# A change to a kernel

A Trainium2 kernel in Tile for eight cores. Each change is traced through the code before it is run; then its result is given, and at the end why.

## The inputs

From the reference program:

~~~python
D_MODEL = 2048
BATCH = 1
SEQ = 256
DEPTH = 2
GRID_W = 64
CTX_LEN = 256
N_MIXERS = 3
HEAD_DIM = 128
N_HEADS = D_MODEL // HEAD_DIM
N_KV_HEADS = 4
GQA_GROUP = N_HEADS // N_KV_HEADS
Q_BLOCK = 128
ROPE_THETA = 10000.0
D_FF = -(-8 * D_MODEL // (3 * 256)) * 256
HYENA_EMB = 33
HYENA_ORDER = 64
HYENA_FAST_DECAY = 0.3
HYENA_SLOW_DECAY = 1.5
HYENA_TARGET = 1e-2
N_MOD = 6
NORM_EPS = 1e-6
F32 = jnp.float32
kernel_name = 'hybrid_hyena_shortconv_gqa_dit_trunk'
_drawn_inputs = setup_float32
def setup_float32(seed: int = 0) -> dict:
    key = jax.random.key(0)
    n_a = len(range(0, DEPTH, N_MIXERS))
    n_b = len(range(1, DEPTH, N_MIXERS))
    n_c = len(range(2, DEPTH, N_MIXERS))
    keys = iter(jax.random.split(key, 40))
    def nrm(shape, scale):
        return jax.random.normal(next(keys), shape, F32) * scale
    d, f = D_MODEL, D_FF
    qkv_cols = (N_HEADS + 2 * N_KV_HEADS) * HEAD_DIM
    return {
        'x': nrm((BATCH, SEQ, d), 1.0),
        'c': nrm((BATCH, d), 1.0),
        'ctx': nrm((BATCH, CTX_LEN, d), 1.0),
        'c_ctx': nrm((d,), 1.0),
        'norm1_g': 1.0 + nrm((DEPTH, d), 0.02),
        'norm2_g': 1.0 + nrm((DEPTH, d), 0.02),
        'w_mod': nrm((DEPTH, d, N_MOD * d), 0.5 * d ** -0.5),
        'b_mod': nrm((DEPTH, N_MOD * d), 0.02),
        'ffn_w_gate': nrm((DEPTH, d, f), d ** -0.5),
        'ffn_w_up': nrm((DEPTH, d, f), d ** -0.5),
        'ffn_w_down': nrm((DEPTH, f, d), f ** -0.5),
        'hy_w_in': nrm((n_a, d, 3 * d), d ** -0.5),
        'hy_b_in': nrm((n_a, 3 * d), 0.02),
        'hy_short_w': nrm((n_a, 3, 3 * d), 3 ** -0.5),
        'hy_short_b': nrm((n_a, 3 * d), 0.02),
        'hy_f_w1': nrm((n_a, HYENA_EMB, HYENA_ORDER), HYENA_EMB ** -0.5),
        'hy_f_b1': nrm((n_a, HYENA_ORDER), 0.1),
        'hy_f_w2': nrm((n_a, HYENA_ORDER, HYENA_ORDER), HYENA_ORDER ** -0.5),
        'hy_f_b2': nrm((n_a, HYENA_ORDER), 0.1),
        'hy_f_w3': nrm((n_a, HYENA_ORDER, HYENA_ORDER), HYENA_ORDER ** -0.5),
        'hy_f_b3': nrm((n_a, HYENA_ORDER), 0.1),
        'hy_f_w4': nrm((n_a, HYENA_ORDER, 2 * d), 0.01),
        'hy_f_freq': 1.0 + nrm((n_a, HYENA_ORDER), 0.02),
        'hy_skip': nrm((n_a, d), 1.0),
        'hy_w_out': nrm((n_a, d, d), d ** -0.5),
        'hy_b_out': nrm((n_a, d), 0.02),
        'sc_w_in': nrm((n_b, d, 3 * d), d ** -0.5),
        'sc_conv_w': nrm((n_b, 3, d), 3 ** -0.5),
        'sc_w_out': nrm((n_b, d, d), d ** -0.5),
        'at_w_qkv': nrm((n_c, d, qkv_cols), d ** -0.5),
        'at_q_g': 1.0 + nrm((n_c, HEAD_DIM), 0.02),
        'at_k_g': 1.0 + nrm((n_c, HEAD_DIM), 0.02),
        'at_w_o': nrm((n_c, d, d), d ** -0.5),
        'final_g': 1.0 + nrm((d,), 0.02),
    }
def setup_float32(seed=0):
    import zlib
    import numpy as np
    out = dict(_drawn_inputs(seed))
    spreads = {}
    factors = {'norm1_g': 2.882,
     'norm2_g': 6.739,
     'hy_b_in': 3.446,
     'hy_short_b': 3.93,
     'hy_f_b1': 3.921,
     'hy_f_b2': 3.534,
     'hy_f_b3': 2.883,
     'hy_f_freq': 8.0,
     'hy_b_out': 45.847,
     'final_g': 8.09}
    for name, (base, spread) in spreads.items():
        noise = np.random.default_rng([zlib.crc32(name.encode()), seed]).standard_normal(out[name].shape)
        drawn = base * np.exp(spread * noise) if base else spread * noise
        out[name] = jnp.asarray(drawn.astype(out[name].dtype))
    for name, factor in factors.items():
        out[name] = (out[name] * factor).astype(out[name].dtype)
    return out
def setup_inputs():
    return {k: jnp.asarray(v).astype(jnp.bfloat16) for k, v in setup_float32(0).items()}
~~~

## The kernel

This version passes the check below. Parts that the changes do not touch are left out, as marked.

~~~python
import math
import ml_dtypes
import numpy as np
import concourse.bass as bass
import concourse.tile as tile
from concourse import mybir
BF = mybir.dt.bfloat16
F32 = mybir.dt.float32
I32 = mybir.dt.int32
ACT = mybir.ActivationFunctionType
ALU = mybir.AluOpType
AX = mybir.AxisListType
ALL = ("core_a", "core_b", "hbm")
D = 2048
T = 256
FS = 704
EPS = 1e-6
GROUP = [list(range(8))]
V_BMOD, V_N1, V_N2, V_BIN, V_SW, V_SB, V_SKIP, V_BOUT, V_SCW, V_FG = (
    0, 12, 14, 16, 19, 28, 31, 32, 33, 36)
NV = 37
def input_shard_spec():
# ... lines 23 to 34 left out
def _consts():
# ... lines 36 to 39 left out
    C = np.cos(ang)
    S = np.sin(ang)
# ... lines 42 to 53 left out
    decay = np.exp(-t * np.abs(deltas)[None, :]).astype(np.float32)
    b = lambda a: np.ascontiguousarray(a).astype(ml_dtypes.bfloat16)
    return dict(fwd=b(fwd), wf=wf, zT=np.ascontiguousarray(z.T), decay=b(decay),
                idb=b(np.eye(128)), idf=np.eye(128, dtype=np.float32))
def chunk(t0, n, pieces=None):
    st = n + 2 + (n % 2)
    pieces = pieces or [(t0, n)]
    return dict(t0=t0, n=n, st=st, pieces=pieces, L=2 * st + 2 * len(pieces))
def kernel(tc, ins, outs):
    nc = tc.nc
    with tc.manual_schedule(engines={mybir.EngineType.PE, mybir.EngineType.SP, mybir.EngineType.Pool}):
        _body(tc, nc, ins, outs[0])
def _body(tc, nc, ins, out):
    v_, s_, t_ = nc.vector, nc.scalar, nc.tensor
    cst = {k: nc.inline_tensor(a, name=f"c_{k}") for k, a in _consts().items()}
    pools = []
    def open_pool(cm):
        pools.append(cm)
        return cm.__enter__()
    one = open_pool(tc.sbuf_pool(name="one", bufs=1))
# ... lines 74 to 78 left out
    def bank(shape=None, dt=F32):
        return pm.tile(shape or [128, 512], dt, name="mm", tag="mm")
    def misc(shape=None, dt=F32):
        return px.tile(shape or [128, 512], dt, name="ms", tag="ms")
    wdma, held = [], []
    def load(dst, src, depth=4):
        i = nc.sync.dma_start(out=dst, in_=src)
        if held:
            tc.add_manual_dep(
                i.ins, held.pop().ins.name,
                mybir.DependencyInfo(mybir.DependencyClass.Sync, mybir.DependencyReason.DATA), reason="message first")
        if len(wdma) >= depth:
            tc.add_manual_dep(
                i.ins, wdma[-depth].ins.name,
                mybir.DependencyInfo(mybir.DependencyClass.Sync, mybir.DependencyReason.DATA),
                reason="throttle")
        wdma.append(i)
        return i
    hA = w8p.tile([128, 4096], BF, name="w8", tag="w8")
    hB = w8p.tile([128, 4096], BF, name="w8", tag="w8")
    xtok = w8p.tile([128, 4096], BF, name="w8", tag="w8")[:].rearrange("p (a c) -> p a c", a=2)
    nc.sync.dma_start(out=xtok[:, 0, :], in_=ins["x"][0, 0:128, :])
    pid = nc.sync.partition_id()
    def cols(ap, k):
        return ap[:, bass.ds(pid * 256 + k * D, 256)] if k is not None else ap[:, bass.ds(pid * 256, 256)]
    g_ = nc.gpsimd
    c_row = one.tile([16, 128], BF, name="c_row")
    s_.dma_start(out=c_row[:], in_=ins["c"].rearrange("o (k p) -> (o k) p", p=128))
    idb = one.tile([128, 128], BF, name="idb")
    s_.dma_start(out=idb[:], in_=cst["idb"][:, :])
    vr0 = one.tile([16, 256], BF, name="vr0")
# ... lines 110 to 113 left out
    wf = one.tile([128, 2], F32, name="wf")
    nc.gpsimd.dma_start(out=wf[:], in_=cst["wf"][:, :])
    x_tm = hB[:, 2048:2560].rearrange("p (a c) -> p a c", a=2)
    vrow = one.tile([NV - 16, 256], BF, name="vrow")
    def slot():
        return w8p.tile([128, 4096], BF, name="w8", tag="w8")
    wm, w_in, w_out, w_gu, w_dn = {}, {}, {}, {}, {}
    def load_cols(store, key, src, k):
        store[key] = v = slot()[:].rearrange("p (kt c) -> p kt c", c=256)
        s2 = src.rearrange("(kt p) c -> p kt c", p=128)
        for h in range(4):
            sl = s2[:, 4 * h:4 * h + 4, :]
            load(v[:, 4 * h:4 * h + 4, :], sl if k is None else sl[:, :, bass.ds(pid * 256 + k * D, 256)])
            yield
    def load_mod(l, k):
        yield from load_cols(wm, (l, k), ins["w_mod"][l], k)
    def load_in(l, k):
        yield from load_cols(w_in, (l, k), ins["hy_w_in" if l == 0 else "sc_w_in"][0], k)
    def load_out(l):
        yield from load_cols(w_out, l, ins["hy_w_out" if l == 0 else "sc_w_out"][0], None)
    def load_gu(l, gi):
        g = ins["ffn_w_gate"][l].rearrange("(kt p) c -> p kt c", p=128)
        u = ins["ffn_w_up"][l].rearrange("(kt p) c -> p kt c", p=128)
        for c0, w, step in (((0, 320, 4), (320, 384, 4))[gi],):
            t = wgp.tile([128, 16, 2 * w], BF, name=f"gu{gi}", tag=f"gu{gi}")
            w_gu[l, gi] = t
            for h in range(0, 16, step):
                hs = slice(h, h + step)
                load(t[:, hs, 0:w], g[:, hs, c0:c0 + w], 3)
                yield
                load(t[:, hs, w:2 * w], u[:, hs, c0:c0 + w], 3)
                yield
    TILE_ROWS = (0, 128, 256, 320, 448, 576)
    def load_dn0():
        src = ins["ffn_w_down"][0]
        w_dn[0] = tl = []
        for m in range(3):
            w = slot()[:].rearrange("p (a c) -> p a c", a=2)
            tl.append(w)
            if m == 1:
                v_.memset(w[0:64, 0, :], 0.0)
# ... lines 155 to 166 left out
    def load_dn1():
# ... lines 168 to 170 left out
        for m in range(3):
            w = slot()[:].rearrange("p (k c) -> p k c", c=256)
            tl.append(w)
            if m == 1:
                g_.memset(w[0:64, 0:8, :], 0.0)
# ... lines 176 to 198 left out
    KA = hB[:, 0:1024].rearrange("p (a f) -> p a f", a=2)
    KB = hB[:, 1024:2048].rearrange("p (a f) -> p a f", a=2)
# ... lines 201 to 207 left out
    fw1 = one.tile([33, 64], BF, name="fw1")
    g_.dma_start(out=fw1[:], in_=ins["hy_f_w1"][0])
    fv_row = one.tile([4, 64], BF, name="fv_row")
    fw23 = one.tile([64, 2, 64], BF, name="fw23")
# ... lines 212 to 215 left out
    idf = one.tile([128, 128], F32, name="idf")
    def vr(i, n):
        return vrow[i - 16:i - 16 + n, :]
# ... lines 219 to 262 left out
    pieces = stream()
    def feed(n, hold=None):
        while len(wdma) < n:
            next(pieces)
        if hold is not None:
            held.append(hold)
    feed(10)
    v_.tensor_copy(idf[:], idb[:])
    ones_b = one.tile([128, 1], BF, name="ones_b")
    v_.memset(ones_b[:], 1.0)
    ones_f = one.tile([128, 128], F32, name="ones_f")
    v_.memset(ones_f[:], math.sqrt(D))
    sc = one.tile([128, 16], BF, name="sc")
# ... lines 276 to 278 left out
    xs = one.tile([128, 2, 256], F32, name="xs")
    def own_x():
        for j in range(2):
            p = misc([128, 1024], BF)
            for tt in range(2):
                t_.transpose(p[:, tt * 128:(tt + 1) * 128], x_tm[:, tt, j * 128:(j + 1) * 128], idb[:])
            v_.tensor_copy(xs[:, j, :], p[:, 0:256])
    vc = one.tile([128, 2, NV], F32, name="vc")
    def vcol(idx, j):
        return vc[:, j, idx:idx + 1]
    md = one.tile([128, 2, 12], F32, name="md")
    def mod_mm(l, k):
        w = wm[l, k]
        p = misc()
        for j in range(2):
            for kt in range(16):
                t_.matmul(p[:, j:j + 1], w[:, kt, j * 128:(j + 1) * 128], sc[:, kt:kt + 1],
                          start=kt == 0, stop=kt == 15)
        i = l * 6 + k
        v_.tensor_tensor(md[:, :, i:i + 1], p[:, 0:2].unsqueeze(2), vc[:, :, V_BMOD + i:V_BMOD + i + 1], ALU.add)
    gg = one.tile([128, 2, 4], F32, name="gg")
    def make_g(i, l, k, vbase):
        m = l * 6 + k
        v_.scalar_tensor_tensor(gg[:, :, i:i + 1], md[:, :, m:m + 1], 1.0, vc[:, :, vbase + l:vbase + l + 1],
                                ALU.add, ALU.mult)
    mdc = lambda l, k: [md[:, j, l * 6 + k:l * 6 + k + 1] for j in range(2)]
    ggc = lambda i: [gg[:, j, i:i + 1] for j in range(2)]
    CH_IN = chunk(0, 256, [(0, 128), (128, 128)])
    CH0 = [chunk(0, 129, [(0, 128), (128, 1)]), chunk(129, 127)]
    CH1 = [chunk(0, 128), chunk(128, 128)]
    XL = 272
    buf_a = one.tile([128, 2, 8 * XL], BF, name="buf_a")
    buf_b = one.tile([128, 2, 8 * XL], BF, name="buf_b")
    r_act = [one.tile([128, 8, 774], BF, name=f"ract{c}") for c in range(2)]
    r_in = buf_a[:].rearrange("p c f -> p (c f)")[:, 0:8 * 520].rearrange("p (r f) -> p r f", r=8)
    r_sh = one.tile([128, 8, 6], BF, name="r_sh")
    r_ya = [buf_a[:, c, :].rearrange("p (r f) -> p r f", r=8) for c in range(2)]
    r_yb = [buf_b[:, c, :].rearrange("p (r f) -> p r f", r=8) for c in range(2)]
    r_yl = [r_ya, r_yb]
    r_zl = [r_yb, r_act]
    def gather(cc, i, dst, src):
        inc = cc.remote_dma_broadcast_einops(dst, src, remote_sem=cc.sems[i], repeat="R p f -> S p R f")
        cc.wait_inc(cc.sems[i], inc, acquire=[dst])
    def scatter(cc, i, dst, src):
        inc = cc.remote_dma_broadcast_einops(dst, src, remote_sem=cc.sems[i], rearrange="R p S f -> S p R f")
        cc.wait_inc(cc.sems[i], inc, acquire=[dst])
    def send_x(x, g, sh, ch):
        n, st, t0, L = ch["n"], ch["st"], ch["t0"], ch["L"]
        snd = wk.tile([128, 530], BF, name="snd", tag="snd")
        sq = wk.tile([128, 2, 256], BF, name="sq", tag="sq")
        v_.memset(snd[:, 0:L].rearrange("p (a b) -> p a b", b=2)[:, st:, :], 0.0)
        for j in range(2):
            v_.memset(snd[:, j * st + n:(j + 1) * st], 0.0)
            if sh is not None:
                v_.tensor_copy(snd[:, j * st + n:j * st + n + 1], sh[j])
        for j in range(2):
            s_.activation(sq[:, j, 0:n], x[:, j, t0:t0 + n], ACT.Square)
            v_.tensor_scalar(snd[:, j * st:j * st + n], x[:, j, t0:t0 + n], g[j], None, ALU.mult)
        return snd, sq
    def send_ss(cc, i, dst, snd, sq, ch, hold=None):
        st, t0, L = ch["st"], ch["t0"], ch["L"]
        for q, (a, m) in enumerate(ch["pieces"]):
            p = misc()
            for j in range(2):
                t_.matmul(p[0:m, 0:1], sq[:, j, a - t0:a - t0 + m], ones_b[:], start=j == 0, stop=j == 1)
            o = 2 * st + 2 * q
            last = v_.tensor_copy(snd[0:m, o:o + 2].bitcast(F32), p[0:m, 0:1])
        if hold:
            feed(hold, last)
            feed(hold + 1)
        gather(cc, i, dst[:, :, 0:L].bitcast(F32), snd[:, 0:L].bitcast(F32))
    def rstd(ssv, npc, axis=AX.X):
        rs = wk.tile([128, 2], F32, name="rs", tag="rs")
        v_.tensor_reduce(rs[:, 0:npc], ssv, axis, ALU.add)
        h = wk.tile([128, 2], F32, name="rsh", tag="rsh")
        v_.tensor_scalar(h[:, 0:npc], rs[:, 0:npc], D * EPS, 0.5, ALU.add, ALU.mult)
        y = wk.tile([128, 2], F32, name="rsy", tag="rsy")
# ... lines 356 to 362 left out
    def rstd_prep(dst, ch, ssv=None):
        st, L = ch["st"], ch["L"]
        if ssv is None:
            ssv = dst[:, :, 2 * st:L].bitcast(F32).rearrange("p r i -> p i r")
        y = rstd(ssv, len(ch["pieces"]))
        dgs = []
        for q, (a, m) in enumerate(ch["pieces"]):
            dg = wk.tile([128, 128], F32, name="dg", tag=f"dg{q}")
            v_.tensor_scalar(dg[0:m, 0:m], idf[0:m, 0:m], y[0:m, q:q + 1], None, ALU.mult)
            dgs.append(dg)
        return dgs
    def rstd_rows(dgs, ch):
        n = ch["n"]
        rb = wk.tile([128, 256], F32, name="rb", tag="rb")
        p = misc()
        for q, (a, m) in enumerate(ch["pieces"]):
            o = a - ch["t0"]
            t_.matmul(p[:, o:o + m], ones_f[0:m, :], dgs[q][0:m, 0:m], start=True, stop=True)
        v_.tensor_copy(rb[:, 0:n], p[:, 0:n])
        return rb
    def rhs(dst, ch, kt, extra=0):
        R, j, st = kt // 2, kt % 2, ch["st"]
        return dst[:, R, j * st:j * st + ch["n"] + extra]
    F = {}
    def filt_layer(li):
        if li == 0:
            w1f = one.tile([33, 64], F32, name="w1f")
            v_.tensor_copy(w1f[:], fw1[:])
            w23f = one.tile([64, 2, 64], F32, name="w23f")
            fv = one.tile([64, 4], F32, name="fv")
# ... lines 393 to 401 left out
        arg = wk.tile([128, 256], F32, name="arg", tag="t1")[0:64, :]
        v_.tensor_scalar(arg, p[0:64, 0:256], fv[:, li:li + 1], fv[:, 3:4], ALU.add, ALU.mult)
        kk = wk.tile([128, 256], F32, name="kk", tag="ca")[0:64, :]
# ... lines 405 to 411 left out
        else:
            F["h"] = one.tile([64, 256], BF, name="h_bf")
            s_.activation(F["h"][:], kk, ACT.Sin, scale=-6.283185)
    def filt_time():
        for tt in range(2):
            p = misc()
            t_.matmul(p[:, 0:512], F["h"][:, tt * 128:(tt + 1) * 128], fw4.rearrange("h b c -> h (b c)"),
                      start=True, stop=True)
            v_.tensor_tensor(kf[:, tt, :], p[:, 0:256], decay[:, tt, :], ALU.mult)
            v_.tensor_tensor(kb[:, tt, :], p[:, 256:512], decay[:, tt, :], ALU.mult)
            if tt == 0:
                nc.gpsimd.memset(kb[0:1, 0, :], 0.0)
            s_.activation(nkb[:, tt, :], kb[:, tt, :], ACT.Copy, scale=-1.0)
    def inv_sines():
        nc.gpsimd.tensor_copy(isn[:, :, :], fwd[:, :, 256:512])
        nc.gpsimd.memset(isn[:, :, 0:1], 0.0)
        nc.gpsimd.memset(isn[0:1, 0, 0:256:2], 1.0)
        nc.gpsimd.memset(isn[0:1, 0, 1:256:2], -1.0)
    def filt_spec(ft):
        p = misc()
        cs, ss = slice(ft * 128, (ft + 1) * 128), slice(256 + ft * 128, 256 + (ft + 1) * 128)
        for o, sl, kk in ((0, cs, kb), (256, ss, nkb)):
            for tt in range(2):
                t_.matmul(p[:, o:o + 256], fwd[:, tt, sl], kf[:, tt, :], start=tt == 0, stop=False)
            for tt in range(2):
                t_.matmul(p[:, o:o + 256], fwd[:, tt, sl], kk[:, tt, :], start=False, stop=tt == 1)
        w = wf[:, ft:ft + 1]
        s_.activation(KA[:, ft, 0:256], p[:, 0:256], ACT.Copy, scale=w)
        s_.activation(KA[:, ft, 256:512], p[:, 0:256], ACT.Copy, scale=w)
        s_.activation(KB[:, ft, 0:256], p[:, 256:512], ACT.Copy, scale=w)
        v_.tensor_scalar(KB[:, ft, 256:512], p[:, 256:512], w, -1.0, ALU.mult, ALU.mult)
        if ft == 0:
            nc.gpsimd.memset(KB[0:1, 0, :], 0.0)
            p = misc()
            for q in range(4):
                t_.matmul(p[0:1, 0:256], fwd[:, q % 2, 256:257], (kf if q < 2 else kb)[:, q % 2, :],
                          start=q == 0, stop=q == 3)
            s_.activation(KA[0:1, 0, 256:512], p[0:1, 0:256], ACT.Copy, scale=wf[0:1, 0:1])
    def in_tile(l, dst, ch, k, j, extra):
        p = bank()
        n = ch["n"]
        for kt in range(16):
            t_.matmul(p[:, 0:n + extra], w_in[l, k][:, kt, j * 128:(j + 1) * 128],
                      rhs(dst, ch, kt, extra), start=kt == 0, stop=kt == 15)
        return p
    H = {}
    def hy_evac(p, k, j, rb):
        bias = wk.tile([128, 2], F32, name="hbias", tag=f"hb{k}")
        v_.tensor_tensor(bias[:, 0:1], p[:, 256:257], vcol(V_BIN + k, j), ALU.add)
        hf = wk.tile([128, 258], BF, name="hf", tag=f"hf{k}")
        v_.tensor_scalar(hf[:, 0:258:257], bias[:, 0:1].to_broadcast([128, 2]), -1.0, None, ALU.mult)
        v_.scalar_tensor_tensor(bias[:, 1:2], bias[:, 0:1], wsum[:, j, k:k + 1], vcol(V_SB + k, j), ALU.mult, ALU.add)
        v_.tensor_tensor(hf[:, 1:257], p[:, 0:256], rb[:], ALU.mult)
        return hf, bias
    def hy_conv(hb, k, j):
        hf, bias = hb
        u = H["u"]
        p = bank()
        for tap in range(3):
            t_.matmul(p[:, 0:256], dconv[:, tap * 3 + k, j, :], hf[:, tap:tap + 256], start=tap == 0, stop=tap == 2)
        if k == 1:
            v_.scalar_tensor_tensor(H["vx"][:, j, :], p[:, 0:256], bias[:, 1:2], u[:, 4 + j, :], ALU.add, ALU.mult)
        else:
            s_.activation(u[:, k * 2 + j, :], p[:, 0:256], ACT.Identity, bias=bias[:, 1:2])
    def hy_T(j):
        pt = misc([128, 1024], BF)
        for tt in range(2):
            t_.transpose(pt[:, tt * 128:(tt + 1) * 128], H["vx"][:, j, tt * 128:(tt + 1) * 128], idb[:])
        s_.activation(H["uT"][:, :, j * 128:(j + 1) * 128],
                      pt[:, 0:256].rearrange("p (a b) -> p a b", b=128), ACT.Copy)
    def hy_F(ft):
        M, uT = H["M"], H["uT"]
        p = bank()
        for tt in range(2):
            t_.matmul(p[:, 0:256], fwd[:, tt, ft * 128:(ft + 1) * 128], uT[:, tt, :], start=tt == 0, stop=tt == 1)
        for tt in range(2):
            t_.matmul(p[:, 256:512], fwd[:, tt, 256 + ft * 128:256 + (ft + 1) * 128], uT[:, tt, :],
                      start=tt == 0, stop=tt == 1)
        v_.tensor_tensor(M[:, ft, 0:2, :].rearrange("p a c -> p (a c)"), p[:], KA[:, ft, :], ALU.mult)
        v_.tensor_tensor(M[:, ft, 2:4, :].rearrange("p a c -> p (a c)"), p[:], KB[:, ft, :], ALU.mult)
    def hy_inv(cc, i, c, ch):
        t0, n = ch["t0"], ch["n"]
        M = H["M"]
        z = wk.tile([128, 260], BF, name="z", tag="z")
        for j in range(2):
            p = bank()
            t_.matmul(p[:, 0:n], dskip[:, j, :], H["vx"][:, j, t0:t0 + n], start=True, stop=False)
            for ft in range(2):
                for q in (0, 3, 1, 2):
                    tr = fwd[:, ft, t0:t0 + n] if q in (0, 3) else isn[:, ft, t0:t0 + n]
                    t_.matmul(p[:, 0:n], M[:, ft, q, j * 128:(j + 1) * 128], tr,
                              start=False, stop=ft == 1 and q == 2)
            zi = v_.tensor_tensor(z[:, j * n:(j + 1) * n], p[:, 0:n], H["u"][:, j, t0:t0 + n], ALU.mult)
        gather(cc, i, r_zl[0][c][:, :, 0:2 * n], z[:, 0:2 * n])
        return zi
    def out_j(l, c, ch, j, g):
        n, t0 = ch["n"], ch["t0"]
        p = bank()
        for kt in range(16):
            R, jj = kt // 2, kt % 2
            t_.matmul(p[:, 0:n], w_out[l][:, kt, j * 128:(j + 1) * 128],
                      r_zl[l][c][:, R, jj * n:(jj + 1) * n], start=kt == 0, stop=kt == 15)
        v_.scalar_tensor_tensor(xs[:, j, t0:t0 + n], p[:, 0:n], g[j], xs[:, j, t0:t0 + n], ALU.mult, ALU.add)
    acts = {}
    def gu_begin(c, n):
        act = wk.tile([128, 774], BF, name="act", tag="act")
        v_.memset(act[0:64, 2 * n:3 * n], 0.0)
        acts[c] = act
    def gu_mm(l, c, ch, i, mid=None):
        n, dst = ch["n"], r_yl[l][c]
        e = 1 if c == 0 else 0
        p = bank()
        w = w_gu[l, i // 3]
        if i < 3:
            tiles = ((0, 2), (3, 1), (4,))[i]
        else:
            tiles = (i - 3, i)
        for h, q in enumerate(tiles):
            if h and mid:
                mid()
            for kt in range(16):
                t_.matmul(p[:, h * 256:h * 256 + n + e], w[:, kt, q * 128:(q + 1) * 128], rhs(dst, ch, kt, e),
                          start=kt == 0, stop=kt == 15)
        return p
    LO, HI = slice(0, 64), slice(64, 128)
    def gu_out(act, i, sl, t2, bu, sg, n):
        v_.scalar_tensor_tensor(act[sl, i * n:(i + 1) * n], t2[sl, 0:n], bu, sg[sl, 0:n], ALU.add, ALU.mult)
    def ftile(k):
        return wk.tile([128, 130], F32, name=f"f{k}", tag=("f1", "f2", "f3", "si", "sa", "sb2")[k - 1])
    def gu_evac(l, c, ch, i, p, rb, bias):
        n, act = ch["n"], acts[c]
        if c == 0:
            v_.tensor_copy(bias[:, i, :], p[:].rearrange("p (a b) -> p a b", b=256)[:, :, n])
        t1, sg, t2 = ftile(1), ftile(2), ftile(3)
        v_.tensor_tensor(t1[:, 0:n], p[:, 0:n], rb[:, 0:n], ALU.mult)
        s_.activation(sg[:, 0:n], t1[:, 0:n], ACT.Silu, bias=bias[:, i, 0:1])
        v_.tensor_tensor(t2[:, 0:n], p[:, 256:256 + n], rb[:, 0:n], ALU.mult)
        gu_out(act, i, slice(0, 128), t2, bias[:, i, 1:2], sg, n)
    def swap_silu(sg, t1, b, n):
        s_.activation(sg[HI, 0:n], t1[LO, 0:n], ACT.Silu, bias=b[LO])
        s_.activation(sg[LO, 0:n], t1[HI, 0:n], ACT.Silu, bias=b[HI])
    def gu_evac0(l, c, ch, p0, p1, rb, bias):
        n, act = ch["n"], acts[c]
        if c == 0:
            v_.tensor_copy(bias[:, 0, 0:1], p0[:, n:n + 1])
            v_.tensor_copy(bias[LO, 2, 0:1], p0[LO, 256 + n:257 + n])
            v_.tensor_copy(bias[HI, 0, 1:2], p0[HI, 256 + n:257 + n])
            v_.tensor_copy(bias[LO, 0, 1:2], p1[LO, n:n + 1])
            v_.tensor_copy(bias[HI, 1, 1:2], p1[HI, n:n + 1])
            v_.tensor_copy(bias[:, 1, 0:1], p1[:, 256 + n:257 + n])
        t1, sg, t2 = ftile(1), ftile(2), ftile(3)
        v_.tensor_tensor(t1[:, 0:n], p0[:, 0:n], rb[:, 0:n], ALU.mult)
        swap_silu(sg, t1, bias[:, 0, 0:1], n)
        v_.tensor_tensor(t2[HI, 0:n], p0[HI, 256:256 + n], rb[HI, 0:n], ALU.mult)
        v_.tensor_tensor(t2[LO, 0:n], p1[LO, 0:n], rb[LO, 0:n], ALU.mult)
        gu_out(act, 0, slice(0, 128), t2, bias[:, 0, 1:2], sg, n)
        t1h, sgh = ftile(4), ftile(5)
        v_.tensor_tensor(t1h[LO, 0:n], p0[LO, 256:256 + n], rb[LO, 0:n], ALU.mult)
        s_.activation(sgh[HI, 0:n], t1h[LO, 0:n], ACT.Silu, bias=bias[LO, 2, 0:1])
        t1, sg, t2 = ftile(1), ftile(2), ftile(3)
        v_.tensor_tensor(t1[:, 0:n], p1[:, 256:256 + n], rb[:, 0:n], ALU.mult)
        swap_silu(sg, t1, bias[:, 1, 0:1], n)
        v_.tensor_tensor(t2[HI, 0:n], p1[HI, 0:n], rb[HI, 0:n], ALU.mult)
        return sg, sgh, t2
    def gu_evac2(l, c, ch, st, p2, rb, bias):
        n, act = ch["n"], acts[c]
        sg, sgh, t2 = st
        if c == 0:
            v_.tensor_copy(bias[LO, 1, 1:2], p2[LO, n:n + 1])
            v_.tensor_copy(bias[HI, 2, 1:2], p2[HI, n:n + 1])
        v_.tensor_tensor(t2[LO, 0:n], p2[LO, 0:n], rb[LO, 0:n], ALU.mult)
        gu_out(act, 1, slice(0, 128), t2, bias[:, 1, 1:2], sg, n)
        t2h = ftile(6)
        v_.tensor_tensor(t2h[HI, 0:n], p2[HI, 0:n], rb[HI, 0:n], ALU.mult)
        gu_out(act, 2, HI, t2h, bias[HI, 2, 1:2], sgh, n)
    def act_send(cc, i, c, ch, g0, g1):
        n = ch["n"]
        sl = slice(g0 * n, g1 * n)
        gather(cc, i, r_act[c][:, :, sl], acts[c][:, sl])
    def dn_ch(cc, i, c, ch, hooks={}):
        n, act = ch["n"], acts[c]
        snd = r_act[c][:, :, 258:258 + 2 * n]
        for R in range(8):
            p = bank()
            for j in range(2):
                for t in range(6):
                    t_.matmul(p[:, j * n:(j + 1) * n], w_dn[0][t // 2][:, t % 2, (2 * R + j) * 128:(2 * R + j + 1) * 128],
                              act[:, t * n:(t + 1) * n], start=t == 0, stop=t == 5)
            if R in hooks:
                hooks[R]()
            if R % 2 == 0:
                s_.activation(snd[:, R, :], p[:, 0:2 * n], ACT.Copy)
            else:
                v_.tensor_copy(snd[:, R, :], p[:, 0:2 * n])
        scatter(cc, i, r_act[c][:, :, 0:2 * n], snd)
    def sum_ch(c, ch, g):
        n, t0 = ch["n"], ch["t0"]
        p = bank()
        for R in range(8):
            t_.matmul(p[:, 0:2 * n], idb[:], r_act[c][:, R, 0:2 * n], start=R == 0, stop=R == 7)
        for j in range(2):
            v_.scalar_tensor_tensor(xs[:, j, t0:t0 + n], p[:, j * n:(j + 1) * n], g[j], xs[:, j, t0:t0 + n],
                                    ALU.mult, ALU.add)
    def dn_tok(c, ch):
        n = ch["n"]
        p = [bank(), bank()]
        for h, ts in ((0, range(4)), (1, range(4)), (0, (4, 5)), (1, (4, 5))):
            for t in ts:
                for R in range(8):
                    t_.matmul(p[h][:, 0:128], r_act[c][:, R, t * n:(t + 1) * n],
                              w_dn[1][t // 2][:, t % 2 * 8 + R, h * 128:(h + 1) * 128], start=t + R == 0, stop=t + R == 12)
        return p
    def res_tok(cc, i, c, p, xt, g2r, fgr):
        t1 = wk.tile([128, 256], F32, name="o1", tag="t1")
        x2 = wk.tile([128, 256], F32, name="o2", tag="ca")
        snd = wk.tile([128, 530], BF, name="snd", tag="snd")
        jk = wk.tile([128, 256], F32, name="jk", tag="rb")
        for h in range(2):
            sl = slice(h * 128, (h + 1) * 128)
            v_.tensor_tensor(t1[:, sl], p[h][:, 0:128], g2r[:, sl], ALU.mult)
            v_.tensor_tensor(x2[:, sl], t1[:, sl], xt[:, c, sl], ALU.add)
            s_.activation(jk[:, sl], x2[:, sl], ACT.Square, accum_out=snd[:, 256 + 2 * h:258 + 2 * h].bitcast(F32))
            v_.tensor_tensor(snd[:, sl], x2[:, sl], fgr[:, sl], ALU.mult)
        if c == 0:
            gather(cc, i, r_ya[c][:, :, 0:260].bitcast(F32), snd[:, 0:260].bitcast(F32))
        else:
            gather(cc, i + 1, r_ya[c][:, :, 256:260].bitcast(F32), snd[:, 256:260].bitcast(F32))
            gather(cc, i, r_ya[c][:, :, 0:256].bitcast(F32), snd[:, 0:256].bitcast(F32))
    def final_tok(c):
        dst = r_ya[c]
        y = rstd(dst[:, :, 256:260].bitcast(F32), 1, AX.XY)
        o = fo[:, c * 2048:(c + 1) * 2048]
        ov, sv = o.rearrange("p (r f) -> p r f", r=8), dst[:, :, 0:256]
        na = 0 if c == 0 else 2
        if na:
            s_.activation(ov[:, 8 - na:8, :], sv[:, 8 - na:8, :], ACT.Copy, scale=y[:, 0:1])
        for lo, hi, eng in ((0, 4, nc.sync), (4, 8, nc.scalar)):
            hi2 = min(hi, 8 - na)
            v_.tensor_scalar(ov[:, lo:hi2, :], sv[:, lo:hi2, :], y[:, 0:1], None, ALU.mult)
            eng.dma_start(out=out[0, c * 128:(c + 1) * 128, lo * 256:hi * 256], in_=o[:, lo * 256:hi * 256])
    def short_evac(p, k, j, c, ch, rb, q, bias, xv):
        n, t0 = ch["n"], ch["t0"]
        b = bias[:, 2 * k + j, :]
        if c == 0:
            v_.tensor_copy(b, p[:, n:n + 1])
        t1 = wk.tile([128, 130], F32, name="si", tag="si")
        v_.tensor_tensor(t1[:, 0:n], p[:, 0:n], rb[:, 0:n], ALU.mult)
        if k == 2:
            s_.activation(xv[:, 0:n], t1[:, 0:n], ACT.Identity, bias=b)
        else:
            v_.scalar_tensor_tensor(q[:, j, 1 + t0:1 + t0 + n], t1[:, 0:n], b, xv[:, 0:n], ALU.add, ALU.mult)
    def short_tap(j, ch, q):
        n, t0 = ch["n"], ch["t0"]
        a = wk.tile([128, 130], F32, name="sa", tag="sa")
        s_.activation(a[:, 0:n], q[:, j, t0:t0 + n], ACT.Copy, scale=vcol(V_SCW, j))
        return a
    def short_conv(a, j, ch, q):
        n, t0 = ch["n"], ch["t0"]
        b = wk.tile([128, 130], F32, name="sb2", tag="sb2")
        v_.scalar_tensor_tensor(b[:, 0:n], q[:, j, t0 + 1:t0 + 1 + n], vcol(V_SCW + 1, j), a[:, 0:n], ALU.mult, ALU.add)
        o = wk.tile([128, 256], F32, name="cv", tag="ca" if j else "t1")
        v_.scalar_tensor_tensor(o[:, 0:n], q[:, j, t0 + 2:t0 + 2 + n], vcol(V_SCW + 2, j), b[:, 0:n], ALU.mult, ALU.add)
        return o
    def short_gate(p, j, c, ch, zch, rb, bias, cv, edge, z):
        n, m = ch["n"], zch["n"]
        b = bias[:, j, :]
        if c == 0:
            v_.tensor_copy(b, p[:, n:n + 1])
        t1 = wk.tile([128, 130], F32, name="si", tag="si")
        v_.tensor_tensor(t1[:, 0:n], p[:, 0:n], rb[:, 0:n], ALU.mult)
        o = c
        v_.scalar_tensor_tensor(z[:, j * m + o:(j + 1) * m], t1[:, 0:m - o], b, cv[:, o:m], ALU.add, ALU.mult)
        if c == 0:
            v_.tensor_scalar(edge[:, j:j + 1], t1[:, m:m + 1], b, None, ALU.add)
        else:
            return v_.tensor_tensor(z[:, j * m:j * m + 1], edge[:, j:j + 1], cv[:, 0:1], ALU.mult)
    def vec_prep():
        for j in range(2):
            p = misc([128, 1024], BF)
            t_.transpose(p[:, 0:NV - 16], vrow[:, j * 128:(j + 1) * 128], idb[0:NV - 16, 0:NV - 16])
            v_.tensor_copy(vc[:, j, 16:NV], p[:, 0:NV - 16])
        v_.tensor_tensor(wsum[:], vc[:, :, V_SW:V_SW + 3], vc[:, :, V_SW + 3:V_SW + 6], ALU.add)
        v_.tensor_tensor(wsum[:], wsum[:], vc[:, :, V_SW + 6:V_SW + 9], ALU.add)
    def diags(k):
        for tap in range(3):
            for j in range(2):
                v_.tensor_scalar(dconv[:, tap * 3 + k, j, :], idb[:], vcol(V_SW + tap * 3 + k, j), None, ALU.mult)
    def warm(k):
        p = misc()
        for _ in range(k):
            t_.matmul(p[:].rearrange("p (a b) -> p a b", a=4), idb[:], idb[:].unsqueeze(1).to_broadcast([128, 4, 128]),
                      start=True, stop=True)
    wsum = one.tile([128, 2, 3], F32, name="wsum")
    dskip = one.tile([128, 2, 128], BF, name="dskip")
    gbo = one.tile([128, 2], F32, name="gbo")
    H["u"] = u = hyu
    H["vx"] = hyvx
    H["uT"] = hyuT
    H["M"] = hyM
    fb = [one.tile([128, 6, 2], F32, name=f"fb{l}") for l in range(2)]
    with tc.collective(replica_groups=GROUP, sems=6, shared_outs=[buf_a[:], buf_b[:], r_sh[:]]) as cc:
        E = mybir.EngineType
        with tc.manual_schedule(engines={E.PE, E.SP, E.Pool, E.DVE, E.Activation}):
            filt_layer(0)
            for j in range(2):
                p = misc([128, 1024], BF)
                t_.transpose(p[:, 0:16], vr0[:, j * 128:(j + 1) * 128], idb[0:16, 0:16])
                v_.tensor_copy(vc[:, j, 0:16], p[:, 0:16])
            mod_mm(0, 1)
            ssh = wk.tile([128, 6], BF, name="ssh", tag="ssh")
            v_.scalar_tensor_tensor(ssh[:, 0:4].bitcast(F32).unsqueeze(2), md[:, :, 1:2], 1.0,
                                    vc[:, :, V_N1:V_N1 + 1], ALU.add, ALU.mult)
            filt_layer(1)
            mod_mm(0, 0)
            feed(10, v_.tensor_copy(ssh[:, 4:6], md[:, :, 0:1].rearrange("p j o -> p (j o)")))
            feed(22)
            gather(cc, 0, r_sh[:].bitcast(F32), ssh[:].bitcast(F32))
            warm(5)
            x4 = r_in[:, :, 0:516].rearrange("p r (j n) -> p r j n", j=2)
            gsv = r_sh[:].bitcast(F32)
            ss_in = wk.tile([128, 2], F32, name="ss_in", tag="ss_in")
            def sq_x(tt):
                s_.activation(hB[:, 0:2048], xtok[:, tt, :], ACT.Square, accum_out=ss_in[:, tt:tt + 1])
            sq_x(0)
            v_.tensor_copy(x4[:, :, :, 256], r_sh[:, :, 4:6])
            for q in range(4):
                p = bank([128, 1024], BF)
                for a in range(4):
                    kt = 4 * q + a
                    for tt in range(2):
                        o = a * 256 + tt * 128
                        t_.transpose(p[:, o:o + 128], xtok[:, tt, kt * 128:(kt + 1) * 128], idb[:])
                for a in range(4):
                    kt = 4 * q + a
                    gk = gsv[:, kt // 2, kt % 2:kt % 2 + 1]
                    if q % 2:
                        s_.activation(x4[:, kt // 2, kt % 2, 0:256], p[:, a * 256:(a + 1) * 256], ACT.Copy, scale=gk)
                    else:
                        v_.tensor_scalar(x4[:, kt // 2, kt % 2, 0:256], p[:, a * 256:(a + 1) * 256], gk, None, ALU.mult)
            v0 = in_tile(0, r_in, CH_IN, 2, 0, 1)
            filt_layer(2)
            sq_x(1)
            v1 = in_tile(0, r_in, CH_IN, 2, 1, 1)
            vec_prep()
            dgs = rstd_prep(None, CH_IN, ss_in[:].unsqueeze(2))
            diags(2)
        feed(111)
        filt_time()
        a0 = in_tile(0, r_in, CH_IN, 1, 0, 1)
        a1 = in_tile(0, r_in, CH_IN, 1, 1, 1)
        rb = rstd_rows(dgs, CH_IN)
        v0 = hy_evac(v0, 2, 0, rb)
        v1 = hy_evac(v1, 2, 1, rb)
        a0 = hy_evac(a0, 1, 0, rb)
        diags(1)
        a1 = hy_evac(a1, 1, 1, rb)
        filt_spec(0)
        hy_conv(v0, 2, 0)
        hy_conv(v1, 2, 1)
        own_x()
        inv_sines()
        hy_conv(a0, 1, 0)
        filt_spec(1)
        diags(0)
        for j in range(2):
            v_.tensor_scalar(dskip[:, j, :], idb[:], vcol(V_SKIP, j), None, ALU.mult)
        b0 = hy_evac(in_tile(0, r_in, CH_IN, 0, 0, 1), 0, 0, rb)
        hy_T(0)
        hy_conv(a1, 1, 1)
        b1 = hy_evac(in_tile(0, r_in, CH_IN, 0, 1, 1), 0, 1, rb)
        hy_T(1)
        hy_conv(b0, 0, 0)
        mod_mm(0, 2)
        hy_F(0)
        hy_F(1)
        hy_conv(b1, 0, 1)
        warm(2)
        for j in range(2):
            v_.tensor_tensor(gbo[:, j:j + 1], mdc(0, 2)[j], vcol(V_BOUT, j), ALU.mult)
            s_.activation(xs[:, j, :], xs[:, j, :], ACT.Identity, bias=gbo[:, j:j + 1])
        hy_inv(cc, 1, 0, CH0[0])
        hy_inv(cc, 2, 1, CH0[1])
        mod_mm(0, 4)
        make_g(1, 0, 4, V_N2)
        warm(3)
        mod_mm(0, 3)
        warm(2)
        def outs(l, c, ch, g1):
            out_j(l, c, ch, 0, g1)
            out_j(l, c, ch, 1, g1)
        rbk = {}
        def gu_phase(l, CH, pairs, mid=None):
            rbs, pend = rbk.setdefault(l, ([None, None], [[], []]))
            for c, i in pairs:
                if i == 0:
                    pend[c] = [rstd_prep(r_yl[l][c], CH[c])]
                    gu_begin(c, CH[c]["n"])
                p = gu_mm(l, c, CH[c], i, mid)
                if i == 0:
                    pend[c].append(p)
                    continue
                if i == 1:
                    rbs[c] = rstd_rows(pend[c][0], CH[c])
                    pend[c].append(gu_evac0(l, c, CH[c], pend[c][1], p, rbs[c], fb[l]))
                elif i == 2:
                    gu_evac2(l, c, CH[c], pend[c][2], p, rbs[c], fb[l])
                else:
                    gu_evac(l, c, CH[c], i, p, rbs[c], fb[l])
        outs(0, 0, CH0[0], mdc(0, 2))
        s0 = send_x(xs, ggc(1), mdc(0, 3), CH0[0])
        out_j(0, 1, CH0[1], 0, mdc(0, 2))
        send_ss(cc, 3, r_yl[0][0], *s0, CH0[0])
        out_j(0, 1, CH0[1], 1, mdc(0, 2))
        s1 = send_x(xs, ggc(1), None, CH0[1])
        warm(4)
        send_ss(cc, 4, r_yl[0][1], *s1, CH0[1])
        mod_mm(0, 5)
        warm(1)
        gu_phase(0, CH0, [(0, 0)])
    with tc.collective(replica_groups=GROUP, sems=8, shared_outs=[buf_b[:], r_act[0][:], r_act[1][:]]) as cc:
        gu_phase(0, CH0, [(0, 1), (1, 0), (1, 1), (0, 2), (0, 3), (0, 4), (0, 5), (1, 2)])
        dn_ch(cc, 0, 0, CH0[0])
        gu_phase(0, CH0, [(1, 3), (1, 4), (1, 5)])
        mod_mm(1, 1)
        make_g(2, 1, 1, V_N1)
        mod_mm(1, 0)
        sum_ch(0, CH0[0], mdc(0, 5))
        x0 = send_x(xs, ggc(2), mdc(1, 0), CH0[0])
        ms = tc.manual_schedule(engines={E.PE, E.SP, E.Pool, E.DVE, E.Activation})
        ms.__enter__()
        dn_ch(cc, 1, 1, CH0[1], {1: lambda: send_ss(cc, 2, r_yb[0], *x0, CH0[0])})
        q = one.tile([128, 768], F32, name="q", tag="uq")[:, 0:516].rearrange("p (j n) -> p j n", j=2)
        v_.memset(q[:, :, 0:1], 0.0)
        v_.memset(q[:, :, 257:258], 0.0)
        edge = one.tile([128, 2], F32, name="edge")
        sbias = one.tile([128, 6, 1], F32, name="sbias")
        def short_in(c, k, j):
            return in_tile(1, r_yb[c], CH0[c], k, j, 1 - c)
        def short_head(c):
            dgs = rstd_prep(r_yb[c], CH0[c])
            xv = [wk.tile([128, 130], F32, name="xv", tag="xv") for _ in range(2)]
            p2 = [short_in(c, 2, 0), short_in(c, 2, 1)]
            p1 = [short_in(c, 1, 0)]
            rb = rstd_rows(dgs, CH0[c])
            p1.append(short_in(c, 1, 1))
            for k, ps in ((2, p2), (1, p1)):
                for j in range(2):
                    short_evac(ps[j], k, j, c, CH0[c], rb, q, sbias, xv[j])
            return rb
        def short_tail(c, ps, rb, cv, hold=None):
            m = CH1[c]["n"]
            z = wk.tile([128, 260], BF, name="z", tag="z")
            for j in range(2):
                zi = short_gate(ps[j], j, c, CH0[c], CH1[c], rb, sbias, cv[j], edge, z)
            if hold:
                feed(hold, zi)
                feed(hold + 1)
            gather(cc, 4 + c, r_zl[1][c][:, :, 0:2 * m], z[:, 0:2 * m])
        rb = short_head(0)
        taps = [short_tap(j, CH1[0], q) for j in range(2)]
        sum_ch(1, CH0[1], mdc(0, 5))
        x1 = send_x(xs, ggc(2), None, CH0[1])
        p0 = [short_in(0, 0, 0)]
        send_ss(cc, 3, r_yb[1], *x1, CH0[1])
        cv = [short_conv(taps[j], j, CH1[0], q) for j in range(2)]
        p0.append(short_in(0, 0, 1))
        short_tail(0, p0, rb, cv)
        mod_mm(1, 2)
        mod_mm(1, 4)
        make_g(3, 1, 4, V_N2)
        warm(8)
        rb = short_head(1)
        cv = [short_conv(short_tap(j, CH1[1], q), j, CH1[1], q) for j in range(2)]
        mod_mm(1, 3)
        outs(1, 0, CH1[0], mdc(1, 2))
        s0 = send_x(xs, ggc(3), mdc(1, 3), CH1[0])
        p0 = [short_in(1, 0, 0)]
        send_ss(cc, 6, r_yl[1][0], *s0, CH1[0], 111)
        p0.append(short_in(1, 0, 1))
        short_tail(1, p0, rb, cv, 112)
        rows = []
        def gain_row(r, col):
            row = one.tile([128, 256], F32, name=f"row{r}")
            p = misc()
            for j in range(2):
                dg = wk.tile([128, 128], F32, name="dg", tag=f"dg{j}")
                v_.tensor_scalar(dg[:], idf[:], col[j], None, ALU.mult)
                t_.matmul(p[:, j * 128:(j + 1) * 128], ones_f[:], dg[:], start=True, stop=True)
            v_.tensor_scalar(row[:], p[:, 0:256], 1.0 / math.sqrt(D) if r == 0 else 1.0, None, ALU.mult)
            rows.append(row)
        warm(6)
        gu_phase(1, CH1, [(0, 0)])
        outs(1, 1, CH1[1], mdc(1, 2))
        s1 = send_x(xs, ggc(3), None, CH1[1])
        gu_phase(1, CH1, [(0, 1)], lambda: send_ss(cc, 7, r_yl[1][1], *s1, CH1[1], 116))
        ms.__exit__(None, None, None)
    with tc.collective(replica_groups=GROUP, sems=7, shared_outs=[buf_a[:], r_act[0][:], r_act[1][:]]) as cc:
        feed(129)
        gu_phase(1, CH1, [(0, 2)])
        act_send(cc, 0, 0, CH1[0], 0, 3)
        feed(136)
        xt = one.tile([128, 2, 256], F32, name="xt", tag="uq")
        for c in range(2):
            p = misc()
            for j in range(2):
                t_.transpose(p[:, j * 128:(j + 1) * 128], xs[:, j, c * 128:(c + 1) * 128], idf[:])
            v_.tensor_copy(xt[:, c, :], p[:, 0:256])
        gain_row(1, [vcol(V_FG, j) for j in range(2)])
        warm(2)
        gu_phase(1, CH1, [(1, 0), (1, 1), (1, 2)])
        act_send(cc, 1, 1, CH1[1], 0, 3)
        gu_phase(1, CH1, [(0, 3), (0, 4), (0, 5)])
        act_send(cc, 2, 0, CH1[0], 3, 6)
        gu_phase(1, CH1, [(1, 3), (1, 4)])
        mod_mm(1, 5)
        gu_phase(1, CH1, [(1, 5)])
        gain_row(0, mdc(1, 5))
        act_send(cc, 3, 1, CH1[1], 3, 6)
        fo = slot()
        v_.memset(fo[:, 0:2], 0.0)
        res_tok(cc, 4, 0, dn_tok(0, CH1[0]), xt, rows[1], rows[0])
        p1 = dn_tok(1, CH1[1])
        final_tok(0)
        res_tok(cc, 5, 1, p1, xt, rows[1], rows[0])
        final_tok(1)
    for cm in reversed(pools):
        cm.__exit__(None, None, None)
~~~

## The check

Each version is built for the chip and then run in the instruction-level simulator with its race detector on. The run must end, and the outputs must be finite and agree with the reference within bounds. A version can fail by a data race, a semaphore race, a deadlock, NaN or inf, wrong values, a read of memory that it has not written, or a refusal by the build. The simulator fills memory that was never written with NaN and refuses most reads of bytes that still belong to an earlier tile. Tile gives a tile its slot at its first write; tiles of one tag take their slots in the order in which the code first writes them, while other ready work may be reordered; a deadlock over slots is found when the kernel is built. The race detector takes semaphore waits and drains, with what follows from them, as order. Queue order serves between TensorE's matmuls and transposes, except in the row-tile case below; on another engine it does not order a compute instruction's write after an earlier compute instruction's read, whatever the distance. It also counts as data races, when nothing orders them, two engines on one PSUM bank and 32-partition quadrant, reads included; two matmuls from different row tiles of one tiling mode into one bank and quadrant; and two Pool instructions in which different Q7 cores both read or both write the same 16 partitions, the cores being counted from each operand's start partition. A wait on an engine's compute instruction covers its earlier compute instructions. Most reads of SBUF or PSUM bytes last written under another tensor's name are refused, padding included.

## Change 1, to the kernel above

~~~diff
--- before.py
+++ after.py
@@ -588,7 +588,7 @@
         n = ch["n"]
         sl = slice(g0 * n, g1 * n)
         gather(cc, i, r_act[c][:, :, sl], acts[c][:, sl])
-    def dn_ch(cc, i, c, ch, hooks={}):
+    def dn_ch(cc, i, c, ch, hooks={}, hold=None):
         n, act = ch["n"], acts[c]
         snd = r_act[c][:, :, 258:258 + 2 * n]
         for R in range(8):
@@ -602,7 +602,10 @@
             if R % 2 == 0:
                 s_.activation(snd[:, R, :], p[:, 0:2 * n], ACT.Copy)
             else:
-                v_.tensor_copy(snd[:, R, :], p[:, 0:2 * n])
+                last = v_.tensor_copy(snd[:, R, :], p[:, 0:2 * n])
+        if hold:
+            feed(hold, last)
+            feed(hold + 1)
         scatter(cc, i, r_act[c][:, :, 0:2 * n], snd)
     def sum_ch(c, ch, g):
         n, t0 = ch["n"], ch["t0"]
@@ -755,7 +758,7 @@
             vec_prep()
             dgs = rstd_prep(None, CH_IN, ss_in[:].unsqueeze(2))
             diags(2)
-        feed(111)
+        feed(95)
         filt_time()
         a0 = in_tile(0, r_in, CH_IN, 1, 0, 1)
         a1 = in_tile(0, r_in, CH_IN, 1, 1, 1)
@@ -839,7 +842,7 @@
         x0 = send_x(xs, ggc(2), mdc(1, 0), CH0[0])
         ms = tc.manual_schedule(engines={E.PE, E.SP, E.Pool, E.DVE, E.Activation})
         ms.__enter__()
-        dn_ch(cc, 1, 1, CH0[1], {1: lambda: send_ss(cc, 2, r_yb[0], *x0, CH0[0])})
+        dn_ch(cc, 1, 1, CH0[1], {1: lambda: send_ss(cc, 2, r_yb[0], *x0, CH0[0])}, 95)
         q = one.tile([128, 768], F32, name="q", tag="uq")[:, 0:516].rearrange("p (j n) -> p j n", j=2)
         v_.memset(q[:, :, 0:1], 0.0)
         v_.memset(q[:, :, 257:258], 0.0)
@@ -847,13 +850,17 @@
         sbias = one.tile([128, 6, 1], F32, name="sbias")
         def short_in(c, k, j):
             return in_tile(1, r_yb[c], CH0[c], k, j, 1 - c)
-        def short_head(c):
+        def short_head(c, hook=None):
             dgs = rstd_prep(r_yb[c], CH0[c])
             xv = [wk.tile([128, 130], F32, name="xv", tag="xv") for _ in range(2)]
             p2 = [short_in(c, 2, 0), short_in(c, 2, 1)]
             p1 = [short_in(c, 1, 0)]
             rb = rstd_rows(dgs, CH0[c])
+            if hook:
+                hook()
             p1.append(short_in(c, 1, 1))
+            if hook:
+                send_ss(cc, 3, r_yb[1], *x1s[0], CH0[1], 101)
             for k, ps in ((2, p2), (1, p1)):
                 for j in range(2):
                     short_evac(ps[j], k, j, c, CH0[c], rb, q, sbias, xv[j])
@@ -867,19 +874,18 @@
                 feed(hold, zi)
                 feed(hold + 1)
             gather(cc, 4 + c, r_zl[1][c][:, :, 0:2 * m], z[:, 0:2 * m])
-        rb = short_head(0)
-        taps = [short_tap(j, CH1[0], q) for j in range(2)]
-        sum_ch(1, CH0[1], mdc(0, 5))
-        x1 = send_x(xs, ggc(2), None, CH0[1])
-        p0 = [short_in(0, 0, 0)]
-        send_ss(cc, 3, r_yb[1], *x1, CH0[1])
-        cv = [short_conv(taps[j], j, CH1[0], q) for j in range(2)]
-        p0.append(short_in(0, 0, 1))
+        x1s = []
+        def sum_b():
+            sum_ch(1, CH0[1], mdc(0, 5))
+            x1s.append(send_x(xs, ggc(2), None, CH0[1]))
+        rb = short_head(0, sum_b)
+        cv = [short_conv(short_tap(j, CH1[0], q), j, CH1[0], q) for j in range(2)]
+        p0 = [short_in(0, 0, j) for j in range(2)]
         short_tail(0, p0, rb, cv)
         mod_mm(1, 2)
         mod_mm(1, 4)
         make_g(3, 1, 4, V_N2)
-        warm(8)
+        feed(111)
         rb = short_head(1)
         cv = [short_conv(short_tap(j, CH1[1], q), j, CH1[1], q) for j in range(2)]
         mod_mm(1, 3)
@@ -903,7 +909,7 @@
         gu_phase(1, CH1, [(0, 0)])
         outs(1, 1, CH1[1], mdc(1, 2))
         s1 = send_x(xs, ggc(3), None, CH1[1])
-        gu_phase(1, CH1, [(0, 1)], lambda: send_ss(cc, 7, r_yl[1][1], *s1, CH1[1], 116))
+        gu_phase(1, CH1, [(0, 1)], lambda: send_ss(cc, 7, r_yl[1][1], *s1, CH1[1], 117))
         ms.__exit__(None, None, None)
     with tc.collective(replica_groups=GROUP, sems=7, shared_outs=[buf_a[:], r_act[0][:], r_act[1][:]]) as cc:
         feed(129)
~~~

### Trace

1. The diff in order.
   - `dn_ch` gains `hold`. It names the odd-`R` DVE copy `last` and may call `feed(hold, last)` then `feed(hold + 1)`.
   - `feed(111)` before `filt_time` becomes `feed(95)`, which moves SP weight loads (tags w8, gu0).
   - The second `dn_ch` call passes 95.
   - `short_head` gains `hook`, run before `p1.append(short_in(c, 1, 1))`. After that append it sends semaphore 3 with hold 101.
   - `sum_ch(1)` and `send_x` move into `sum_b`, taps are interleaved with convs, and the two `short_in(0, 0, j)` are adjacent.
   - `warm(8)` becomes `feed(111)`.
   - Hold 116 becomes 117.

2. Is `last` always bound, and is it a legal dependency target? `R` runs 0..7. R=0 goes to ACT, R=1 to DVE, R=7 to DVE, so `last` is the R=7 `tensor_copy` into `snd[:, 7, :]`. The first call leaves `hold` None. An instruction object of this kind already serves as `last` in `send_ss`. The name is bound on every path that uses it.

3. Does the count of loads leave a stale entry in `held`? `feed(n, hold)` loads up to n and then appends; the next load pops.
   - After `feed(95)`, len is 95. `dn_ch` hold 95 loads nothing, appends, and `feed(96)` loads one and pops.
   - Hold 101 loads 97..101, appends, and load 102 pops.
   - `feed(111)` loads 103..111.
   - `send_ss` 6 with hold 111 appends, and 112 pops.
   - `short_tail(1, ..., 112)` appends, and 113 pops.
   - Hold 117 loads 114..117, appends, and 118 pops.
   - `feed(129)` and `feed(136)` follow.

   Each `held` entry meets exactly one load, at the load after its message.

4. Are the weights written before their first reader in program order? `stream` is left out. Four pieces per column matrix and eight per gate/up group are printed. Layer 0 takes mods 24, in 12, out 4, gate/up 16, and down perhaps 12, which makes 68. Mods (1,1) and (1,0) bring 76. In (1,2) and (1,1) bring 84, in (1,0) 88, mod (1,2) 92, mod (1,4) 96. In order of use, everything through `dn_ch(0)` and `mod_mm(1, 0)` lies below 95. `short_head(0)` needs about 84 with 96 issued. `short_in(0, 0, j)` needs about 88 with 102 issued. `mod_mm(1, 4)` needs about 96 with 102 issued. `mod_mm(1, 3)` and `w_out[1]` follow `feed(111)`, where the old total is restored. A few extra pieces would still leave room. The exact order cannot be confirmed from the printed lines, but nothing printed contradicts it.

5. Can a later load wait in a circle? Load 96 waits for the R=7 copy of `dn_ch(1)`. That copy needs PE matmuls on `w_dn[0]` and the hook's `send_ss`, neither of which needs load 96 or later. Load 102 waits for the `send_ss` 3 copy, whose ancestors are `sum_ch(1)`, `idb`, `r_act[1]`, `short_in(0, 1, 1)` and `send_x`; by step 4 these use earlier loads. Slots of tag w8 are first written in the same stream order and matrices are first used in the same order (in 2, 1, 0, mod 2, mod 4), so every release likely remains ahead of its user. The loads keep their order on the SP queue; added there are the waits of loads 96 and 102. The DVE memset in `load_dn0` belongs before `dn_ch(0)`, so it does not move into the DVE-manual region.

6. Does the longer hold of PSUM banks jam? In `short_head(0)` the `mm` tiles are p2[0], p2[1], p1[0], then the `sum_ch` bank, then p1[1]. All but the sum bank stay live until `short_evac`. The DVE order is rb copy, sum updates, send_x, send_ss copy, evacuations. Before, at most four were live at once; now four are live in the end, with the sum bank coming between. The sum bank is freed by the two `scalar_tensor_tensor` writes to `xs`, which depend only on matmuls ahead of p1[1]. With a fifth buffer nothing waits. With only four, p1[1] can take the sum's freed slot, given that slots come from a free pool. A strict ring of four would instead make p1[1] wait for the evacuation of p2[0], behind the `send_ss` copy, whose matmul follows p1[1] on PE: a cycle. The buffer count is in the left-out pool lines, and Tile's slots are drawn from the pool of free ones, so this remains a risk rather than a finding.

7. Does the hook see its inputs? `x1s` is assigned before `short_head(0, sum_b)` runs, `sum_b` appends the `(snd, sq)` pair, and `*x1s[0]` unpacks it. `sum_ch(1)` reads `r_act[1][:, R, 0:254]` after `wait_inc(..., acquire=[dst])` of scatter 1. `send_x` writes all L = 2·130+2 = 262 columns: n=127 and st=130, with zeros in 127..129 of each half, and the trailing pair cleared then filled. No unwritten byte is sent.

8. Do the remote writes remain ordered? The order of transfers is still 2, 1, 3, 4. Gather 3 targets `r_yb[1]`, last read in the previous collective. Gather 4 targets `r_act[0]`; a peer's `sum_ch(0)` comes before its gather 2, which this core has received before z exists. Gather 5 targets `r_act[1]`; a peer's `sum_ch(1)` comes before its gather 3, which `short_head(1)` reads. Each semaphore index is used once in this collective, so no wait can be met by another message.

9. Do the work tags jam? `sa` now has one tap, conv, tap, conv: each `a` is consumed by its own `short_conv` before the next is written. Before, two taps were live, so pressure falls. `cv` uses t1 and ca, read in `short_tail`, with no writer between. `xv` is first written in `short_evac`, after the send, with two tiles as before. In SBUF `sum_b` writes only `snd`, `sq` and `xs`. The ACT order (Square, then Identity of the k=2 evacuation) matches DVE's.

10. Is `q` complete for the convolution? `short_evac` for c=0 writes columns 1..129 and column 0 is memset. CH1[0] reads 0..129. Each range is covered before the tap.

11. What leaves with `warm(8)`? Only matmuls into a `misc` bank nobody reads. Moving hold 116 to 117 shifts one load behind a different point of the SP queue, and its reader comes after `feed(136)` or uses group 0, already issued by 113 in order of use.

12. Forecast. No certain fault appears. The riskiest new access is p1[1] taking a PSUM slot while p2 and p1[0] are live; the `xs` update in `sum_ch`, which frees its bank without needing p1[1], closes it. The remaining doubts are the hidden stream order and the pool size. A pass is the likelier outcome.

Verdict before the run: it passes the check (chance of passing: 82 in 100).

### Result

The version passed the check.

## Why change 1 passed

A near version read memory that it had not written, or went out of bounds:

~~~text
concourse.bass_interp.WorkerFailure: Worker process crashed during simulation: 1 (exit code 1), 2 (exit code 1), 3 (exit code 1), 4 (exit code 1), 7 (exit code 1), 8 (exit code 1)
Worker 1 raised RuntimeError: Attempt to read data for sbuf tensor w8_2060 (id: 160) accessed memory that's potentially conflicting with
- w8_517 (line 119, id: 70)
(The other workers' errors are in this exception's `raised`, and on stderr.)
~~~

From that version to this one:

~~~diff
--- before.py
+++ after.py
@@ -886,4 +886,5 @@
         mod_mm(1, 4)
         make_g(3, 1, 4, V_N2)
+        feed(111)
         rb = short_head(1)
         cv = [short_conv(short_tap(j, CH1[1], q), j, CH1[1], q) for j in range(2)]
~~~

The easiest break is cutting `feed(111)` to `feed(95)` early. Loads are issued only when `feed` pulls pieces, so each reader needs enough calls before it. After `send_ss(cc, 3, ..., 101)` the count is 102. The added `feed(111)` before `rb = short_head(1)` issues 103 to 111, ahead of `mod_mm(1, 3)` and `outs(1, 0, CH1[0], mdc(1, 2))`.

The near version differs only in that line. Its next `feed` is inside `send_ss(cc, 6, ..., 111)`, which follows `outs(1, 0, ...)`. Its message names a read of `w8_2060` meeting bytes of `w8_517`: a weight tile read where its own load had not yet been written. The message does not say which matrix. By the left-out `stream`, with 11 pieces for each down projection, mod (1,4) ends at 97, `w_out[1]` takes 98 to 101 and mod (1,3) takes 102 to 105. Then mod (1,3) had only its first piece loaded, with `kt` 4 to 15 missing. That count ends at 136, matching `feed(136)`. The tile had evidently begun, since an absent key would raise an error at `wm[l, k]`.

The deciding rule, from the check's terms and the message, is that most reads of bytes still held by an earlier tile are refused.

On a chip. No chip run of this version is shown, and a pass in the simulator leaves that open.

The trace in hindsight. The forecast was right. Step 4 decided it: "`mod_mm(1, 3)` and `w_out[1]` follow `feed(111)`, where the old total is restored" is the protection the near run lacks. Step 12 put the riskiest access in PSUM, while the near run failed at the loads that step 4 closed. Step 4 rested on the left-out `stream` order and an assumed 12 down pieces, and step 6 on the unprinted bank count; the pass shows for this version in the simulator that the loads and banks sufficed, not that the assumed order or pieces were right.

To carry over. When a kernel's weight loads are issued by a running count and an early `feed` is lowered, recount the loads issued before each matmul that reads them, especially a tile that a lower total would leave half loaded.
